# A change to a kernel

A Trainium2 kernel in Tile. Each change is traced through the code before it is run; then its result is given, and at the end why.

## The inputs

From the reference program:

~~~python
D_MODEL = 2048
BATCH = 1
SEQ = 256
DEPTH = 1
SB_HEADS = 8
SB_HEAD_DIM = 128
SB_WIDTH = SB_HEADS * SB_HEAD_DIM
SB_BLOCK = 128
SSD_D_INNER = 2048
SSD_HEAD_DIM = 64
SSD_HEADS = SSD_D_INNER // SSD_HEAD_DIM
SSD_GROUPS = 8
SSD_HEADS_PER_GROUP = SSD_HEADS // SSD_GROUPS
SSD_STATE = 128
SSD_CONV = 4
SSD_CHUNK = 256
SSD_CONV_CH = SSD_D_INNER + 2 * SSD_GROUPS * SSD_STATE
MEM_LEN = 256
MEM_HEADS = 4
MEM_HEAD_DIM = 256
MEM_WIDTH = MEM_HEADS * MEM_HEAD_DIM
N_BRANCHES = 3
NORM_EPS = 1e-6
IN_SPLITS = (SB_WIDTH, SB_WIDTH, SB_WIDTH, SB_WIDTH,
             SSD_D_INNER, SSD_CONV_CH, SSD_HEADS,
             MEM_WIDTH, MEM_WIDTH,
             N_BRANCHES * D_MODEL)
IN_WIDTH = sum(IN_SPLITS)
kernel_name = 'hybrid_stickbreak_ssd_memory_gated'
_drawn_inputs = setup_inputs
def setup_inputs(seed: int = 0) -> dict:
    key = jax.random.key(seed)
    ks = jax.random.split(key, 20)
    def dense(k, fan_in, fan_out):
        return jax.random.normal(k, (DEPTH, fan_in, fan_out), jnp.float32) * fan_in ** -0.5
    def gain(k, dim):
        return 1.0 + 0.02 * jax.random.normal(k, (DEPTH, dim), jnp.float32)
    dt0 = jnp.exp(jax.random.uniform(ks[8], (DEPTH, SSD_HEADS), jnp.float32,
                                     float(np.log(1e-3)), float(np.log(1e-1))))
    dt_bias = dt0 + jnp.log(-jnp.expm1(-dt0))
    a_log = jnp.log(jax.random.uniform(ks[9], (DEPTH, SSD_HEADS), jnp.float32, 1.0, 16.0))
    return {
        'x': jax.random.normal(ks[0], (BATCH, SEQ, D_MODEL), jnp.float32),
        'mem': jax.random.normal(ks[1], (BATCH, MEM_LEN, D_MODEL), jnp.float32),
        'norm_w': gain(ks[2], D_MODEL),
        'mem_norm_w': gain(ks[3], D_MODEL),
        'w_in': dense(ks[4], D_MODEL, IN_WIDTH),
        'b_gate': 0.01 * jax.random.normal(ks[5], (DEPTH, N_BRANCHES * D_MODEL), jnp.float32),
        'conv_w': jax.random.normal(ks[6], (DEPTH, SSD_CONV, SSD_CONV_CH), jnp.float32) * SSD_CONV ** -0.5,
        'conv_b': 0.01 * jax.random.normal(ks[7], (DEPTH, SSD_CONV_CH), jnp.float32),
        'dt_bias': dt_bias,
        'a_log': a_log,
        'd_skip': 1.0 + 0.1 * jax.random.normal(ks[10], (DEPTH, SSD_HEADS), jnp.float32),
        'ssd_norm_w': gain(ks[11], SSD_D_INNER),
        'w_mem_kv': dense(ks[12], D_MODEL, 2 * MEM_WIDTH),
        'w_branch_sb': dense(ks[13], SB_WIDTH, D_MODEL),
        'w_branch_ssd': dense(ks[14], SSD_D_INNER, D_MODEL),
        'w_branch_mem': dense(ks[15], MEM_WIDTH, D_MODEL),
        'w_out': dense(ks[16], D_MODEL, D_MODEL),
        'final_norm_w': 1.0 + 0.02 * jax.random.normal(ks[17], (D_MODEL,), jnp.float32),
    }
def setup_inputs(seed=0):
    import zlib
    import numpy as np
    out = dict(_drawn_inputs(seed))
    spreads = {}
    factors = {'norm_w': 3.555,
     'mem_norm_w': 8.0,
     'b_gate': 26.698,
     'conv_b': 58.076,
     'ssd_norm_w': 48.512,
     'final_norm_w': 8.01,
     'd_skip': 8.0}
    for name, (base, spread) in spreads.items():
        noise = np.random.default_rng([zlib.crc32(name.encode()), seed]).standard_normal(out[name].shape)
        drawn = base * np.exp(spread * noise) if base else spread * noise
        out[name] = __import__('jax').numpy.asarray(drawn.astype(out[name].dtype))
    for name, factor in factors.items():
        out[name] = (out[name] * factor).astype(out[name].dtype)
    return out
~~~

## The kernel

This version passes the check below. Parts that the changes do not touch are left out, as marked.

~~~python
# ... lines 1 to 4 stand in the diff
import concourse.tile as tile
from concourse import mybir
from concourse.masks import make_identity
from concourse._compat import with_exitstack
F32 = mybir.dt.float32
F32R = mybir.dt.float32r
AF = mybir.ActivationFunctionType
ALU = mybir.AluOpType
AX = mybir.AxisListType
P = 128
D = 2048
T = 256
NKT = D // P
GW = 512
# ... lines 19 to 24 stand in the diff
MEM_HEADS = 4
SSD_GROUPS = 8
SSD_HEADS = 32
C_SBQ, C_SBK, C_SBV, C_SBZ = 0, 1024, 2048, 3072
C_SSDZ, C_XBC, C_DT = 4096, 6144, 10240
C_MEMQ, C_MEMZ, C_GATE = 10272, 11296, 12320
# ... lines 31 to 37 left out
):
    nc = tc.nc
    const = ctx.enter_context(tc.tile_pool(name="const", bufs=1))
    big = ctx.enter_context(tc.tile_pool(name="big", bufs=16))
    stage = ctx.enter_context(tc.tile_pool(name="stage", bufs=3))
    tmp = ctx.enter_context(tc.tile_pool(name="tmp", bufs=2))
    sm = ctx.enter_context(tc.tile_pool(name="sm", bufs=4))
    dram = ctx.enter_context(tc.tile_pool(name="dram", bufs=1, space=bass.MemoryType.DRAM))
    psA = ctx.enter_context(tc.tile_pool(name="psA", bufs=4, space=bass.MemoryType.PSUM))
    psB = ctx.enter_context(tc.tile_pool(name="psB", bufs=4, space=bass.MemoryType.PSUM))
    cnt = [0]
    def nm(s):
        cnt[0] += 1
        return f"{s}_{cnt[0]}"
# ... lines 52 to 60 stand in the diff
        return tmp.tile(shape, F32, tag="tq", name=nm(n), bufs=2)
    def small(shape, n="small"):
# ... lines 63 to 71 stand in the diff
    convw = const.tile([P, 4, 32], F32, name="convw")
    normw, ssdw, convb = vecs[:, 0:16], vecs[:, 16:32], vecs[:, 32:64]
    vrows_m = tb([16, P], "vrows_m")
    nc.scalar.dma_start(vrows_m, mem_norm_w.rearrange("(r c) -> r c", c=P))
    ones = const.tile([P, P], F32, name="ones")
    nc.gpsimd.memset(ones, 1.0)
    ident = const.tile([P, P], F32, name="ident")
    make_identity(nc, ident)
    mhalf = const.tile([P, 2], F32, name="mhalf")
    nc.gpsimd.memset(mhalf, -0.5)
# ... lines 82 to 92 stand in the diff
    lower = const.tile([P, P], F32, name="lower")
    nc.gpsimd.affine_select(out=lower, in_=ones, compare_op=ALU.is_ge, fill=0.0,
                            base=0, pattern=[[1, P]], channel_multiplier=-1)
    smask = const.tile([P, 3, P], F32, name="smask")
    nc.gpsimd.memset(smask, 0.0)
    for i in (0, 2):
        nc.gpsimd.affine_select(out=smask[:, i], in_=smask[:, 1], compare_op=ALU.is_gt,
                                fill=NEG, base=0, pattern=[[1, P]], channel_multiplier=-1)
    dmask = const.tile([P, P], F32, name="dmask")
# ... lines 102 to 104 left out
    dtb, arow, drow = hrow[:, 0], hrow[:, 1], hrow[:, 2]
    rs_mem = const.tile([P, 2], F32, name="rs_mem")
    rs_x = const.tile([P, 2], F32, name="rs_x")
    rbc_m = const.tile([P, T], F32, name="rbc_m")
    rbc_x = const.tile([P, T], F32, name="rbc_x")
    dts = const.tile([P, 2, SSD_HEADS], F32, name="dts")
    nac = const.tile([P, 2, SSD_HEADS], F32, name="nac")
    edge = const.tile([P, 2, SSD_HEADS], F32, name="edge")
    def rsqrt_mean(dst, ss, n, k):
        m = small([P, k], "ms")
        nc.gpsimd.tensor_scalar(m, ss, 1.0 / n, EPS, ALU.mult, ALU.add)
        nc.gpsimd.tensor_tensor(dst, m, mhalf[:, 0:k], ALU.pow)
# ... lines 117 to 127 stand in the diff
            self.lo = [slot([P, 8, T], F32R, n + "l") for _ in range(nk // 8)]
# ... lines 129 to 136 stand in the diff
                next(lane[0])
                return
# ... lines 139 to 158 stand in the diff
            raw = load_chunk(w, c0, GW, k0, kc)
            if before is not None:
                before(k0)
            wh = stage.tile([P, kc, GW], F32R, tag="wh", name=nm("wh"))
            wl = stage.tile([P, kc, GW], F32R, tag="wl", name=nm("wl"))
            split(wh, wl, raw)
            for j in range(kc):
                kt = k0 + j
                lh, ll = lhs.at(kt)
                first, last = kt == 0, kt == nk - 1
                if cols:
                    for b in range(4):
                        a = acc[b // 2][:, (b % 2) * T:(b % 2 + 1) * T]
                        bs = slice(b * P, (b + 1) * P)
                        nc.tensor.matmul(a, wh[:, j, bs], lh, start=first and b % 2 == 0,
                                         stop=False, skip_group_check=True)
                        nc.tensor.matmul(a, wh[:, j, bs], ll, start=False, stop=False,
                                         skip_group_check=True)
                        nc.tensor.matmul(a, wl[:, j, bs], lh, start=False, stop=last,
                                         skip_group_check=True)
                    continue
                for t in range(2):
                    a = acc[t]
                    tt = slice(t * P, (t + 1) * P)
                    nc.tensor.matmul(a, lh[:, tt], wh[:, j], start=first, stop=False)
# ... lines 184 to 194 stand in the diff
                nc.vector.tensor_tensor(dst[:, b0 + 2 * pr:b0 + 2 * pr + 2], acc[pr],
                                        scale.unsqueeze(1).to_broadcast([P, 2, T]), ALU.mult)
# ... lines 197 to 207 stand in the diff
                u = tq([P, 2, T], "u")
                nc.vector.tensor_tensor(u, acc[pr], scale.unsqueeze(1).to_broadcast([P, 2, T]),
                                        ALU.mult)
                bs = slice(b0 + 2 * pr, b0 + 2 * pr + 2)
                split(dst.hi[0][:, bs], dst.lo[0][:, bs], u)
        return evac
    def to_split_rows(hi, lo, c0, scales):
        def evac(acc):
            for t in range(2):
                split(hi[:, t, c0:c0 + GW], lo[:, t, c0:c0 + GW], acc[t],
                      scale=scales[:, t:t + 1])
        return evac
    def to_rows(dst, c0, scales):
        def evac(acc):
            for t in range(2):
                nc.scalar.activation(dst[:, t, c0:c0 + GW], acc[t], AF.Copy,
                                     scale=scales[:, t:t + 1])
        return evac
    def load_rows(src, n):
        rows = [slot([P, D], F32, n) for _ in range(2)]
        def part(c0, c1):
            for t in range(2):
                nc.sync.dma_start(rows[t][:, c0:c1], src[t * P:(t + 1) * P, c0:c1])
        return rows, part
    def rows_to_cols(rows, dst, w, k0):
        ps = bank([P, 2, T], "xt")
        for j in range(2):
# ... lines 235 to 251 stand in the diff
    mrows, mload = load_rows(mem, "mrows")
    xrows, xload = load_rows(x, "xrows")
    ss_m = const.tile([P, 2, 4], F32, name="ss_m")
    ss_x = const.tile([P, 2, 4], F32, name="ss_x")
# ... lines 256 to 377 stand in the diff
        for kt in range(NKT):
            for i, part in enumerate(hT.at(kt)):
                nc.tensor.matmul(acc, wd2[:, kt].rearrange("p a b -> p (a b)"), part,
                                 start=(kt + i == 0), stop=(kt == NKT - 1 and i == 1))
            if kt % 4 == 3:
                yield
        dT = tq([64, T], "dT")
        nc.vector.tensor_tensor(dT, acc, rbc_x[0:64], ALU.mult)
        yield
        acc = bank([P, 2, SSD_HEADS], "dtr")
        for t in range(2):
            nc.tensor.matmul(acc[:, t], dT[:, t * P:(t + 1) * P], fold, start=True, stop=True)
        yield
        w = t4([P, 8, 2, SSD_HEADS], "dtw")
        xv, ab, den, r, z, po, adt = (w[:, i] for i in range(7))
        nc.vector.tensor_tensor(xv, acc, dtb.unsqueeze(1).to_broadcast([P, 2, SSD_HEADS]),
# ... lines 394 to 402 stand in the diff
        nc.vector.tensor_tensor(r, r, ab, ALU.mult)
        nc.vector.tensor_tensor(z, r, r, ALU.mult)
        nc.vector.tensor_scalar(po, z, 2.0 / 19.0, 2.0 / 17.0, ALU.mult, ALU.add)
        for k in range(15, 0, -2):
            nc.vector.tensor_tensor(po, po, z, ALU.mult)
            nc.vector.tensor_scalar(po, po, 2.0 / k, None, ALU.add)
            if k % 4 == 3:
                yield
        nc.vector.tensor_tensor(po, po, r, ALU.mult)
        nc.vector.scalar_tensor_tensor(dts.rearrange("p a b -> p (a b)"),
                                       xv.rearrange("p a b -> p (a b)"), 0.0,
                                       po.rearrange("p a b -> p (a b)"), ALU.max, ALU.add)
        nc.vector.tensor_tensor(adt, dts, av.unsqueeze(1).to_broadcast([P, 2, SSD_HEADS]),
                                ALU.mult)
        yield
        ps = bank([P, 3, SSD_HEADS], "acps")
# ... lines 419 to 440 stand in the diff
    for g in range(2):
        gemm(hT, NKT, w_in, C_SBQ + g * GW, to_cols(qS, 4 * g, rbc_x), cols=True)
    for g in range(2):
        gemm(hT, NKT, w_in, C_SBK + g * GW, to_cols(kS, 4 * g, rbc_x), cols=True)
# ... lines 445 to 451 stand in the diff
        nc.tensor.matmul(lg[:, 0:256], kS[:, h, 0:P], qS[:, h], start=True, stop=True)
        nc.tensor.matmul(lg[:, 256:384], kS[:, h, P:T], qS[:, h, P:T], start=True, stop=True)
        yield
# ... lines 455 to 465 stand in the diff
        cu = bank([P, 3 * P], "scu")
        nc.tensor.matmul(cu[:, 0:128], upper, sp[:, 0:128], start=True, stop=True)
        nc.tensor.matmul(cu[:, 128:256], upper, sp[:, 128:256], start=True, stop=False)
        nc.tensor.matmul(cu[:, 128:256], ones, sp[:, 256:384], start=False, stop=True)
# ... lines 470 to 477 stand in the diff
                         skip_group_check=True)
        nc.tensor.matmul(po[:, P:T], vS[:, 1, hs], lm[:, 256:384], start=False, stop=True,
                         skip_group_check=True)
        yield
        o = tq([P, T], "so")
# ... lines 483 to 490 stand in the diff
            for t in range(2):
                nc.scalar.activation(zD[t][:, c0:c0 + GW], acc[t], AF.Copy,
                                     scale=rs_x[:, t:t + 1])
        return evac
    for g in range(4):
        gemm(hT, NKT, w_in, C_SSDZ + g * GW, z_evac(g * GW))
# ... lines 497 to 531 stand in the diff
        cs = slice(g * T, (g + 1) * T)
        xp = bank([P, 2, T], "xp")
        for b in range(2):
            i = 2 * g + b
# ... lines 536 to 543 stand in the diff
        xs = tb([P, 2, T], "xs")
        xe = tq([P, 3, P], "xe")
# ... lines 546 to 590 stand in the diff
    def ssd_cols(g):
        if not oD:
            oD.append(Cols(NKT, "oD"))
        ot = bank([P, 2, T], "dot")
        for b in range(2):
# ... lines 596 to 609 stand in the diff
        ps = bank([P, 2, T], "mt")
        for j in range(2):
# ... lines 612 to 626 stand in the diff
        def evac(acc):
            for t in range(2):
                if br == 0:
                    nc.vector.tensor_tensor(merged[t][:, cs], acc[t], sig[:, t], ALU.mult)
                else:
                    nc.vector.tensor_tensor(sig[:, t], acc[t], sig[:, t], ALU.mult)
# ... lines 633 to 646 stand in the diff
            sig = t4([P, 2, GW], "sig")
            gemm(hT, NKT, w_in, C_GATE + g0 + g * GW, gate_evac(g0 + g * GW, sig))
            gemm(src, nk, wb, g * GW, branch_evac(br, g, sig))
    yo = [slot([P, D], F32, "yo") for _ in range(2)]
    fw = slot([P, D], F32, "fw")
    nc.scalar.dma_start(fw, final_norm_w.partition_broadcast(P))
    ssy = const.tile([P, 2, 5], F32, name="ssy")
    msy = const.tile([P, 2], F32, name="msy")
    def out_half(t, g, acc, xr):
        cs = slice(g * GW, (g + 1) * GW)
        nc.vector.tensor_tensor(yo[t][:, cs], acc, xr, ALU.add)
        junk = tq([P, GW], "junk")
        nc.scalar.activation(junk, yo[t][:, cs], AF.Square, accum_out=ssy[:, t, g:g + 1])
        nc.gpsimd.tensor_tensor(yo[t][:, cs], yo[t][:, cs], fw[:, cs], ALU.mult)
        if g == 2:
            s1 = small([P, 1], "fs")
            nc.vector.tensor_reduce(s1, ssy[:, t, 0:3], AX.X, ALU.add)
            nc.vector.tensor_scalar(msy[:, t:t + 1], s1, 1.0 / D, EPS, ALU.mult, ALU.add)
    def last_half(t, acc, xr):
        for i in range(2):
            cs = slice(3 * GW + i * T, 3 * GW + (i + 1) * T)
            ps = slice(i * T, (i + 1) * T)
            nc.vector.tensor_tensor(yo[t][:, cs], acc[:, ps], xr[:, ps], ALU.add)
            junk = tq([P, T], "junk")
            nc.scalar.activation(junk, yo[t][:, cs], AF.Square,
                                 accum_out=ssy[:, t, 3 + i:4 + i])
            nc.gpsimd.tensor_scalar(msy[:, t:t + 1], ssy[:, t, 3 + i:4 + i], 1.0 / D,
                                    msy[:, t:t + 1], ALU.mult, ALU.add)
        rs = small([P, 1], "frs")
        nc.gpsimd.tensor_tensor(rs, msy[:, t:t + 1], mhalf[:, 0:1], ALU.pow)
        cs = slice(3 * GW, D)
        nc.vector.tensor_tensor(yo[t][:, cs], yo[t][:, cs], fw[:, cs], ALU.mult)
        for c0, c1, eng, dma in ((0, 512, nc.vector, nc.sync), (512, 896, nc.scalar, nc.scalar),
                                 (896, 1408, nc.vector, nc.sync),
                                 (1408, 1664, nc.scalar, nc.scalar),
                                 (1664, 2048, nc.vector, nc.sync)):
# ... lines 683 to 693 left out
    def out_evac(g):
        xr = x_chunk(g)
        def evac(acc):
            for t in range(2):
                out_half(t, g, acc[t], xr[:, t])
        return evac
    for g in range(3):
        gemm(mT[0], NKT, w_out, g * GW, out_evac(g))
    g = 3
    xr = x_chunk(g)
    his, los = [], []
    for k0 in range(0, NKT, KC):
        if k0 % 4 == 0:
            his.append(slot([P, 4, GW], F32R, "wlh"))
# ... lines 708 to 713 stand in the diff
        for kt in range(NKT):
            lh, ll = mT[0].at(kt)
            wh, wl = his[kt // 4][:, kt % 4], los[kt // 4][:, kt % 4]
            nc.tensor.matmul(acc, lh[:, tt], wh, start=(kt == 0), stop=False)
            nc.tensor.matmul(acc, lh[:, tt], wl, start=False, stop=False)
            nc.tensor.matmul(acc, ll[:, tt], wh, start=False, stop=(kt == NKT - 1))
# ... lines 720 to 724 left out
def kernel(**inputs):
# ... lines 726 to 730 left out
    for name in _INS:
# ... lines 732 to 735 left out
        args.append(nc.dram_tensor(f"in_{name}_dram", a.shape, mybir.dt.from_np(a.dtype),
# ... lines 737 to 742 left out
~~~

## The check

Each version is built for the chip and then run in the instruction-level simulator with its race detector on. The run must end, and the outputs must be finite and agree with the reference within bounds. A version can fail by a data race, a semaphore race, a deadlock, NaN or inf, wrong values, a read of memory that it has not written, or a refusal by the build. The simulator fills memory that was never written with NaN and refuses most reads of bytes that still belong to an earlier tile. Tile gives a tile its slot at its first write; tiles of one tag take their slots in the order in which the code first writes them, while other ready work may be reordered; a deadlock over slots is found when the kernel is built.

## Change 1, to the kernel above

~~~diff
--- before.py
+++ after.py
@@ -1,4 +1,4 @@
-import math
+import heapq
 from collections import deque
 from contextlib import ExitStack
 import concourse.bass as bass
@@ -19,6 +19,8 @@
 KC = 2
 EPS = 1e-6
 RAWB = 4
+LATE = 3
+STAT = []
 WARM = 8
 NEG = -1.0e30
 SB_HEADS = 8
@@ -52,9 +54,9 @@
     def slot(shape, dt=F32, n="slot"):
         return big.tile(shape, dt, tag="slot", name=nm(n))
     def t4(shape, n="t4"):
-        return tmp.tile(shape, F32, tag="t4", name=nm(n), bufs=3)
+        return tmp.tile(shape, F32, tag="t4", name=nm(n), bufs=2)
     def ta(shape, n):
-        return tmp.tile(shape, F32, tag="ta", name=nm(n), bufs=3)
+        return tmp.tile(shape, F32, tag="ta", name=nm(n), bufs=4)
     def tb(shape, n, dt=F32):
         return tmp.tile(shape, dt, tag="tb", name=nm(n), bufs=4)
     def tq(shape, n):
@@ -63,9 +65,7 @@
         return sm.tile(shape, F32, tag="small", name=nm(n), bufs=12)
     def bank(shape, n="bank"):
         return psB.tile(shape, F32, tag="bank", name=nm(n))
-    pinned = [True]
-    def pin(ins):
-        return tc.keep_in_program_order(ins) if pinned[0] else ins
+    ctx.enter_context(tc.manual_schedule())
     nc.scalar.preload_act_table_set("silu_and_others")
     memw = const.tile([P, 16], F32, name="memw")
     vecs = const.tile([P, 64], F32, name="vecs")
@@ -82,11 +82,13 @@
     fold = const.tile([64, 32], F32, name="fold")
     nc.gpsimd.tensor_tensor(fold, ident[0:64, 0:32], ident[0:64, 32:64], ALU.add)
     warm = bank([P, P], "warm")
-    for _ in range(WARM):
-        nc.tensor.matmul(warm, ones, ones, start=True, stop=True)
+    def keep_warm(n):
+        for _ in range(n):
+            nc.tensor.matmul(warm, ones, ones, start=True, stop=True)
+    keep_warm(WARM)
     vp = bank([P, 16], "vp")
-    pin(nc.tensor.transpose(vp, vrows_m, ident[0:16, 0:16]))
-    pin(nc.vector.tensor_copy(memw, vp))
+    nc.tensor.transpose(vp, vrows_m, ident[0:16, 0:16])
+    nc.vector.tensor_copy(memw, vp)
     upper = const.tile([P, P], F32, name="upper")
     nc.gpsimd.affine_select(out=upper, in_=ones, compare_op=ALU.is_gt, fill=0.0,
                             base=0, pattern=[[-1, P]], channel_multiplier=1)
@@ -117,11 +119,11 @@
     def split(hi, lo, src, scale=None):
         h32 = hi.bitcast(F32)
         if scale is None:
-            pin(nc.scalar.activation(hi, src, AF.Copy))
-            pin(nc.vector.tensor_tensor(lo, src, h32, ALU.subtract))
+            nc.scalar.activation(hi, src, AF.Copy)
+            nc.vector.tensor_tensor(lo, src, h32, ALU.subtract)
         else:
-            pin(nc.scalar.activation(hi, src, AF.Copy, scale=scale))
-            pin(nc.vector.scalar_tensor_tensor(lo, src, scale, h32, ALU.mult, ALU.subtract))
+            nc.scalar.activation(hi, src, AF.Copy, scale=scale)
+            nc.vector.scalar_tensor_tensor(lo, src, scale, h32, ALU.mult, ALU.subtract)
     class Cols:
         def __init__(self, nk, n):
             self.hi = [slot([P, 8, T], F32R, n + "h") for _ in range(nk // 8)]
@@ -129,8 +131,11 @@
         def at(self, kt):
             return self.hi[kt // 8][:, kt % 8], self.lo[kt // 8][:, kt % 8]
     lanes = [deque(), deque()]
-    post = deque()
-    turn = [0]
+    late = []
+    now = [0]
+    def defer(fn, chunks=LATE):
+        cnt[0] += 1
+        heapq.heappush(late, (now[0] + chunks, cnt[0], fn))
     def advance(lane):
         while lane:
             try:
@@ -139,20 +144,27 @@
             except StopIteration:
                 lane.popleft()
     def pump():
-        turn[0] += 1
-        if post:
-            post.popleft()()
-        advance(lanes[turn[0] % 2])
+        now[0] += 1
+        while late and late[0][0] <= now[0]:
+            heapq.heappop(late)[2]()
+        advance(lanes[now[0] % 2])
+    def finish():
+        while lanes[0] or lanes[1]:
+            STAT.append(now[0])
+            for lane in lanes:
+                advance(lane)
     def drain():
-        while lanes[0] or lanes[1] or post:
+        while lanes[0] or lanes[1] or late:
+            STAT.append(now[0])
             pump()
+    def silu(a, chunks=LATE):
+        defer(lambda: nc.scalar.activation(a, a, AF.Silu), chunks)
     def load_chunk(w, c0, width, k0, kc):
         raw = stage.tile([P, kc, width], F32, tag="raw", name=nm("raw"), bufs=RAWB)
         nc.sync.dma_start(
             raw, w[k0 * P:(k0 + kc) * P, c0:c0 + width].rearrange("(k p) n -> p k n", p=P))
         return raw
-    def gemm(lhs, nk, w, c0, evac, cols=False, before=None, pumps=True,
-             sizes=None):
+    def gemm(lhs, nk, w, c0, evac, cols=False, before=None, sizes=None):
         acc = [psA.tile([P, GW], F32, tag="acc", name=nm("acc")) for _ in range(2)]
         k0 = 0
         for kc in sizes or [KC] * (nk // KC):
@@ -184,11 +196,10 @@
                     nc.tensor.matmul(a, lh[:, tt], wl[:, j], start=False, stop=False)
                     nc.tensor.matmul(a, ll[:, tt], wh[:, j], start=False, stop=last)
             k0 += kc
-            if pumps:
-                pump()
+            pump()
         if cols:
             acc = [a.rearrange("p (b t) -> p b t", t=T) for a in acc]
-        evac(acc)
+        defer(lambda: evac(acc))
     def to_cols(dst, b0, scale):
         def evac(acc):
             for pr in range(2):
@@ -197,11 +208,15 @@
         return evac
     def spread(dst, rs):
         dg = tq([P, 2, P], "dg")
+        for t in range(2):
+            nc.vector.tensor_scalar(dg[:, t], ident, rs[:, t:t + 1], None, ALU.mult)
+        yield
         ps = bank([P, T], "rbc")
         for t in range(2):
-            nc.vector.tensor_scalar(dg[:, t], ident, rs[:, t:t + 1], None, ALU.mult)
             nc.tensor.matmul(ps[:, t * P:(t + 1) * P], ones, dg[:, t], start=True, stop=True)
+        yield
         nc.vector.tensor_copy(dst, ps)
+        yield
     def to_split_cols(dst, b0, scale):
         def evac(acc):
             for pr in range(2):
@@ -235,17 +250,19 @@
             for t in range(2):
                 nc.tensor.transpose(ps[:, j, t * P:(t + 1) * P],
                                     rows[t][:, (k0 + j) * P:(k0 + j + 1) * P], ident)
-        for j in range(2):
-            hi, lo = dst.at(k0 + j)
-            split(hi, lo, ps[:, j], scale=w[:, k0 + j:k0 + j + 1])
+        def rest():
+            for j in range(2):
+                hi, lo = dst.at(k0 + j)
+                split(hi, lo, ps[:, j], scale=w[:, k0 + j:k0 + j + 1])
+        return rest
     def row_squares(rows, ss, q):
         for t in range(2):
             junk = tq([P, 512], "junk")
-            pin(nc.scalar.activation(junk, rows[t][:, q * 512:(q + 1) * 512], AF.Square,
-                                     accum_out=ss[:, t, q:q + 1]))
+            nc.scalar.activation(junk, rows[t][:, q * 512:(q + 1) * 512], AF.Square,
+                                     accum_out=ss[:, t, q:q + 1])
     def row_scales(dst, ss):
         s1 = small([P, 2], "s1")
-        pin(nc.vector.tensor_reduce(s1, ss, AX.X, ALU.add))
+        nc.vector.tensor_reduce(s1, ss, AX.X, ALU.add)
         rsqrt_mean(dst, s1, D, 2)
     memT = Cols(NKT, "memT")
     hT = Cols(NKT, "hT")
@@ -256,122 +273,72 @@
     kT = Cols(8, "kT")
     vh = slot([P, 2, 1024], F32R, "vh")
     vl = slot([P, 2, 1024], F32R, "vl")
-    def before0(k0):
-        if k0 % 2:
-            return
-        if k0 == 0:
-            mload(2 * P, 4 * P)
-            mload(4 * P, 8 * P)
-        elif k0 in (2, 4):
-            mload((k0 + 2) * 2 * P, (k0 + 4) * 2 * P)
-        rows_to_cols(mrows, memT, memw, k0)
-    def mem_scales(acc):
-        row_scales(rs_mem, ss_m)
-        to_split_rows(vh, vl, 0, rs_mem)(acc)
-        spread(rbc_m, rs_mem)
-    def x_steps():
-        ps = bank([P, P], "cwp")
-        vrows_a = tb([P, P], "vrows_a")
-        vrows_b = tb([64, P], "vrows_b")
+    rest0 = []
+    vrows_a = tb([P, P], "vrows_a")
+    vrows_b = tb([64, P], "vrows_b")
+    def vec_loads():
         nc.sync.dma_start(vrows_b[0:16], norm_w.rearrange("(r c) -> r c", c=P))
         nc.sync.dma_start(vrows_b[16:32], ssd_norm_w.rearrange("(r c) -> r c", c=P))
         nc.sync.dma_start(vrows_b[32:64], conv_b.rearrange("(r c) -> r c", c=P))
         nc.sync.dma_start(vrows_a, conv_w.rearrange("j (r c) -> (j r) c", c=P))
         for i, v in enumerate((dt_bias, a_log, d_skip)):
             nc.sync.dma_start(hrow[:, i], v.partition_broadcast(P))
-        yield
+    def before0(k0):
+        if k0 == 0:
+            rest = rows_to_cols(mrows, memT, memw, 0)
+            keep_warm(WARM)
+            rest()
+            mload(2 * P, 4 * P)
+        elif k0 == 1:
+            mload(4 * P, 8 * P)
+        else:
+            rest0.pop()()
+            if k0 in (2, 6):
+                mload((k0 + 6) * P, (k0 + 10) * P)
+        if k0 > 0 and k0 < 14:
+            rest0.append(rows_to_cols(mrows, memT, memw, k0 + k0 % 2 + 2 * (k0 % 2 == 0)))
+        if k0 == 6:
+            vec_loads()
+        if k0 >= 8:
+            xload((k0 - 8) * T, (k0 - 6) * T)
+    def x_steps():
+        ps = bank([P, P], "cwp")
         nc.tensor.transpose(ps, vrows_a, ident)
+        ps2 = bank([P, 64], "vecp")
+        nc.tensor.transpose(ps2, vrows_b, ident[0:64, 0:64])
+        yield
         nc.vector.tensor_copy(convw.rearrange("p a b -> p (a b)"), ps)
-        ps = bank([P, 64], "vecp")
-        nc.tensor.transpose(ps, vrows_b, ident[0:64, 0:64])
-        nc.vector.tensor_copy(vecs, ps)
-        yield
-        for k0 in range(0, NKT, 2):
-            rows_to_cols(xrows, hT, normw, k0)
-            if k0 >= 8:
-                row_squares(xrows, ss_x, (k0 - 8) // 2)
+        nc.vector.tensor_copy(vecs, ps2)
+        lanes[1].append(x_pairs(2))
+        yield from x_pairs(0)
+        row_scales(rs_x, ss_x)
+        yield
+        yield from spread(rbc_x, rs_x)
+    def x_pairs(k1):
+        rest = None
+        for k0 in range(k1, NKT, 4):
+            if rest:
+                rest()
+            rest = rows_to_cols(xrows, hT, normw, k0)
+            if k0 in (4, 6, 8, 10):
+                row_squares(xrows, ss_x, (k0 - 4) // 2)
             yield
-        row_scales(rs_x, ss_x)
-        spread(rbc_x, rs_x)
+        rest()
+        yield
     mload(0, 2 * P)
     def later(acc):
         for q in range(4):
-            post.append(lambda q=q: row_squares(mrows, ss_m, q))
-        post.append(lambda: mem_scales(acc))
-    gemm(memT, NKT, w_mem_kv, 1024, later, before=before0, pumps=False,
+            defer(lambda q=q: row_squares(mrows, ss_m, q), q)
+        defer(lambda: row_scales(rs_mem, ss_m), 3)
+        defer(lambda: to_split_rows(vh, vl, 0, rs_mem)(acc), 5)
+        defer(lambda: lanes[1].appendleft(spread(rbc_m, rs_mem)), 5)
+    gemm(memT, NKT, w_mem_kv, 1024, later, before=before0,
          sizes=[1, 1] + [2] * 7)
-    pinned[0] = False
-    for q in range(4):
-        xload(q * 512, (q + 1) * 512)
     lanes[0].append(x_steps())
     gemm(memT, NKT, w_mem_kv, 1024 + GW, to_split_rows(vh, vl, GW, rs_mem))
     for g in range(2):
         gemm(memT, NKT, w_mem_kv, g * GW, to_split_cols(kT, 4 * g, rbc_m), cols=True)
-    drain()
-    wdt = tb([P, NKT, SSD_HEADS], "wdt")
-    nc.sync.dma_start(wdt, w_in[:, C_DT:C_DT + SSD_HEADS].rearrange("(k p) n -> p k n", p=P))
-    wd2 = tmp.tile([P, NKT, 2, SSD_HEADS], F32R, tag="t4", name=nm("wd2"), bufs=3)
-    split(wd2[:, :, 0], wd2[:, :, 1], wdt)
-    qM = Cols(8, "qM")
-    zM = slot([P, 8, T], F32, "zM")
-    zS = slot([P, 8, T], F32, "zS")
-    for g in range(2):
-        gemm(hT, NKT, w_in, C_MEMQ + g * GW, to_split_cols(qM, 4 * g, rbc_x), cols=True)
-    for dst, c0 in ((zM, C_MEMZ), (zS, C_SBZ)):
-        for g in range(2):
-            gemm(hT, NKT, w_in, c0 + g * GW, to_cols(dst, 4 * g, rbc_x), cols=True)
-    for z in (zM, zS):
-        for q in range(2):
-            ins = nc.scalar.activation(z[:, 4 * q:4 * q + 4], z[:, 4 * q:4 * q + 4], AF.Silu)
-    with tc.issue_after(ins.ins):
-        explog = nc.scalar.preload_act_table_set("natural_log_exp_and_others")
-    oM = Cols(8, "oM")
-    def mem_head(h):
-        lg = bank([P, 2, T], "mlg")
-        for t in range(2):
-            for d in range(2):
-                qh, ql = (a[:, t * P:(t + 1) * P] for a in qM.at(2 * h + d))
-                kh, kl = kT.at(2 * h + d)
-                nc.tensor.matmul(lg[:, t], qh, kh, start=(d == 0), stop=False)
-                nc.tensor.matmul(lg[:, t], qh, kl, start=False, stop=False)
-                nc.tensor.matmul(lg[:, t], ql, kh, start=False, stop=(d == 1))
-        yield
-        mx = small([P, 2], "mx")
-        nc.vector.tensor_reduce(mx, lg, AX.X, ALU.max)
-        nmx = small([P, 2], "nmx")
-        nc.vector.tensor_scalar(nmx, mx, -1.0 / 16.0, None, ALU.mult)
-        pr = ta([P, 2, T], "mpr")
-        sums = small([P, 2], "sums")
-        with tc.issue_after(explog.ins):
-            for t in range(2):
-                nc.scalar.activation(pr[:, t], lg[:, t], AF.Exp, bias=nmx[:, t:t + 1],
-                                     scale=1.0 / 16.0, accum_out=sums[:, t:t + 1])
-        rec = small([P, 2], "rec")
-        nc.vector.reciprocal(rec, sums)
-        for t in range(2):
-            nc.vector.tensor_scalar(pr[:, t], pr[:, t], rec[:, t:t + 1], None, ALU.mult)
-        yield
-        pp = bank([P, 2, T], "mpp")
-        for m in range(2):
-            for t in range(2):
-                nc.tensor.transpose(pp[:, m, t * P:(t + 1) * P], pr[:, t, m * P:(m + 1) * P],
-                                    ident)
-        ph = tb([P, 2, T], "mph", F32R)
-        pl = tb([P, 2, T], "mpl", F32R)
-        split(ph, pl, pp)
-        yield
-        po = bank([P, 2, T], "mpo")
-        for d in range(2):
-            for m in range(2):
-                cs = slice(h * T + d * P, h * T + (d + 1) * P)
-                nc.tensor.matmul(po[:, d], vh[:, m, cs], ph[:, m], start=(m == 0), stop=False)
-                nc.tensor.matmul(po[:, d], vh[:, m, cs], pl[:, m], start=False, stop=False)
-                nc.tensor.matmul(po[:, d], vl[:, m, cs], ph[:, m], start=False, stop=(m == 1))
-        yield
-        o = tq([P, 2, T], "mo")
-        nc.vector.tensor_tensor(o, po, zM[:, 2 * h:2 * h + 2], ALU.mult)
-        split(oM.hi[0][:, 2 * h:2 * h + 2], oM.lo[0][:, 2 * h:2 * h + 2], o)
-        yield
+    finish()
     acT = dram.tile([SSD_HEADS, T], F32, name="acT")
     def dt_steps():
         acc = bank([64, T], "dtp")
@@ -394,9 +361,8 @@
                                 ALU.add)
         av = w[:, 7, 0]
         nc.scalar.activation(ab, xv, AF.Abs)
-        with tc.issue_after(explog.ins):
-            nc.scalar.activation(ab, ab, AF.Exp, scale=-1.0)
-            nc.scalar.activation(av, arow, AF.Exp)
+        nc.scalar.activation(ab, ab, AF.Exp, scale=-1.0)
+        nc.scalar.activation(av, arow, AF.Exp)
         yield
         nc.vector.tensor_scalar(den, ab, 2.0, None, ALU.add)
         nc.vector.reciprocal(r, den)
@@ -419,22 +385,90 @@
         nc.tensor.matmul(ps[:, 0], lower, adt[:, 0], start=True, stop=True)
         nc.tensor.matmul(ps[:, 1], lower, adt[:, 1], start=True, stop=True)
         nc.tensor.matmul(ps[:, 2], ones, adt[:, 0], start=True, stop=True)
+        yield
         nc.vector.tensor_copy(nac, ps[:, 0:2])
         nc.vector.tensor_tensor(edge[:, 0], nac[:, 0], ps[:, 2], ALU.subtract)
         nc.vector.tensor_scalar(edge[:, 1], nac[:, 1], -1.0, None, ALU.mult)
-        with tc.issue_after(explog.ins):
-            nc.scalar.activation(edge, edge, AF.Exp)
+        nc.scalar.activation(edge, edge, AF.Exp)
         yield
         pt = bank([SSD_HEADS, T], "act")
         for t in range(2):
             nc.tensor.transpose(pt[:, t * P:(t + 1) * P], nac[:, t], ident)
+        yield
         at = tq([SSD_HEADS, T], "at")
         nc.vector.tensor_scalar(at, pt, -1.0, None, ALU.mult)
         nc.scalar.dma_start(acT, at)
         yield
-    lanes[0].append(dt_steps())
-    for h in range(MEM_HEADS):
-        lanes[1 - h % 2].append(mem_head(h))
+    wdt = tb([P, NKT, SSD_HEADS], "wdt")
+    nc.sync.dma_start(wdt, w_in[:, C_DT:C_DT + SSD_HEADS].rearrange("(k p) n -> p k n", p=P))
+    wd2 = tmp.tile([P, NKT, 2, SSD_HEADS], F32R, tag="t4", name=nm("wd2"), bufs=2)
+    def start_dt():
+        split(wd2[:, :, 0], wd2[:, :, 1], wdt)
+        lanes[0].append(dt_steps())
+    defer(start_dt, 4)
+    qM = Cols(8, "qM")
+    zM = slot([P, 8, T], F32, "zM")
+    zS = slot([P, 8, T], F32, "zS")
+    for g in range(2):
+        gemm(hT, NKT, w_in, C_MEMQ + g * GW, to_split_cols(qM, 4 * g, rbc_x), cols=True)
+    for dst, c0 in ((zM, C_MEMZ), (zS, C_SBZ)):
+        for g in range(2):
+            gemm(hT, NKT, w_in, c0 + g * GW, to_cols(dst, 4 * g, rbc_x), cols=True)
+    oM = Cols(8, "oM")
+    def mem_head(h):
+        lg = bank([P, 2, T], "mlg")
+        for t in range(2):
+            for d in range(2):
+                qh, ql = (a[:, t * P:(t + 1) * P] for a in qM.at(2 * h + d))
+                kh, kl = kT.at(2 * h + d)
+                nc.tensor.matmul(lg[:, t], qh, kh, start=(d == 0), stop=False)
+                nc.tensor.matmul(lg[:, t], qh, kl, start=False, stop=False)
+                nc.tensor.matmul(lg[:, t], ql, kh, start=False, stop=(d == 1))
+        yield
+        mx = small([P, 2], "mx")
+        nc.vector.tensor_reduce(mx, lg, AX.X, ALU.max)
+        nmx = small([P, 2], "nmx")
+        nc.vector.tensor_scalar(nmx, mx, -1.0 / 16.0, None, ALU.mult)
+        pr = ta([P, 2, T], "mpr")
+        sums = small([P, 2], "sums")
+        for t in range(2):
+            nc.scalar.activation(pr[:, t], lg[:, t], AF.Exp, bias=nmx[:, t:t + 1],
+                                 scale=1.0 / 16.0, accum_out=sums[:, t:t + 1])
+        rec = small([P, 2], "rec")
+        nc.vector.reciprocal(rec, sums)
+        for t in range(2):
+            nc.vector.tensor_scalar(pr[:, t], pr[:, t], rec[:, t:t + 1], None, ALU.mult)
+        yield
+        pp = bank([P, 2, T], "mpp")
+        for m in range(2):
+            for t in range(2):
+                nc.tensor.transpose(pp[:, m, t * P:(t + 1) * P], pr[:, t, m * P:(m + 1) * P],
+                                    ident)
+        yield
+        ph = tb([P, 2, T], "mph", F32R)
+        pl = tb([P, 2, T], "mpl", F32R)
+        split(ph, pl, pp)
+        yield
+        po = bank([P, 2, T], "mpo")
+        for d in range(2):
+            for m in range(2):
+                cs = slice(h * T + d * P, h * T + (d + 1) * P)
+                nc.tensor.matmul(po[:, d], vh[:, m, cs], ph[:, m], start=(m == 0), stop=False)
+                nc.tensor.matmul(po[:, d], vh[:, m, cs], pl[:, m], start=False, stop=False)
+                nc.tensor.matmul(po[:, d], vl[:, m, cs], ph[:, m], start=False, stop=(m == 1))
+        yield
+        o = tq([P, 2, T], "mo")
+        nc.vector.tensor_tensor(o, po, zM[:, 2 * h:2 * h + 2], ALU.mult)
+        split(oM.hi[0][:, 2 * h:2 * h + 2], oM.lo[0][:, 2 * h:2 * h + 2], o)
+        yield
+    def start_mem():
+        nc.scalar.preload_act_table_set("natural_log_exp_and_others")
+        for h in range(MEM_HEADS):
+            lanes[1 - h % 2].append(mem_head(h))
+    for z in (zM, zS):
+        for q in range(2):
+            silu(z[:, 4 * q:4 * q + 4])
+    defer(start_mem)
     qS = slot([P, 8, T], F32, "qS")
     kS = slot([P, 8, T], F32, "kS")
     vS = slot([P, 2, 1024], F32, "vS")
@@ -445,7 +479,6 @@
     for g in range(2):
         gemm(hT, NKT, w_in, C_SBV + g * GW, to_rows(vS, g * GW, rs_x))
     oS = Cols(8, "oS")
-    sb_last = []
     def sb_head(h):
         hs = slice(h * P, (h + 1) * P)
         lg = bank([P, 3 * P], "slg")
@@ -455,11 +488,12 @@
         lm = ta([P, 3 * P], "lm")
         nc.vector.scalar_tensor_tensor(lm, lg, 128.0 ** -0.5,
                                        smask.rearrange("p a b -> p (a b)"), ALU.mult, ALU.add)
+        yield
         sp = tb([P, 3 * P], "sp")
         nc.scalar.activation(sp, lm, AF.Abs)
-        with tc.issue_after(explog.ins):
-            nc.scalar.activation(sp, sp, AF.Exp, scale=-1.0)
-            nc.scalar.activation(sp, sp, AF.Ln, bias=ones[:, 0:1])
+        nc.scalar.activation(sp, sp, AF.Exp, scale=-1.0)
+        nc.scalar.activation(sp, sp, AF.Ln, bias=ones[:, 0:1])
+        yield
         nc.vector.scalar_tensor_tensor(sp, lm, 0.0, sp, ALU.max, ALU.add)
         nc.gpsimd.tensor_tensor(lm, lm, sp, ALU.subtract)
         yield
@@ -470,8 +504,8 @@
         nc.tensor.matmul(cu[:, 256:384], upper, sp[:, 256:384], start=True, stop=True)
         yield
         nc.vector.tensor_tensor(lm, lm, cu, ALU.subtract)
-        with tc.issue_after(explog.ins):
-            sb_last.append(nc.scalar.activation(lm, lm, AF.Exp))
+        yield
+        nc.scalar.activation(lm, lm, AF.Exp)
         yield
         po = bank([P, T], "spo")
         nc.tensor.matmul(po, vS[:, 0, hs], lm[:, 0:256], start=True, stop=False,
@@ -483,8 +517,10 @@
         nc.vector.tensor_tensor(o, po, zS[:, h], ALU.mult)
         split(oS.hi[0][:, h], oS.lo[0][:, h], o)
         yield
-    for h in range(SB_HEADS):
-        lanes[h % 2].append(sb_head(h))
+    def start_sb():
+        for h in range(SB_HEADS):
+            lanes[h % 2].append(sb_head(h))
+    defer(start_sb)
     zD = [slot([P, D], F32, "zD") for _ in range(2)]
     def z_evac(c0):
         def evac(acc):
@@ -497,35 +533,26 @@
     cT = [slot([P, 8, T], F32, "cT") for _ in range(4)]
     def conv_evac(g):
         def evac(acc):
-            for pr in range(2):
-                u2 = tq([P, 2, T], "cu")
-                nc.vector.tensor_tensor(u2, acc[pr], rbc_x.unsqueeze(1).to_broadcast([P, 2, T]),
-                                        ALU.mult)
-                for b in range(2):
-                    post.append(lambda i=4 * g + 2 * pr + b, u=u2[:, b]: taps(u, i))
-        def taps(u, i):
+            for b in range(4):
+                defer(lambda b=b: taps(acc[b // 2][:, b % 2], 4 * g + b), 2 * b)
+        def taps(src, i):
+            u = tq([P, T], "cu")
+            nc.vector.tensor_tensor(u, src, rbc_x, ALU.mult)
             a = cT[i // 8][:, i % 8]
-            nc.scalar.activation(a, u, AF.Identity, bias=convb[:, i:i + 1],
-                                 scale=convw[:, 3, i:i + 1])
+            nc.vector.tensor_scalar(a, u, convw[:, 3, i:i + 1], convb[:, i:i + 1], ALU.mult,
+                                    ALU.add)
             for s in range(1, 4):
                 nc.vector.scalar_tensor_tensor(a[:, s:T], u[:, 0:T - s],
                                                convw[:, 3 - s, i:i + 1], a[:, s:T],
                                                ALU.mult, ALU.add)
         return evac
-    def silu(a):
-        while len(sb_last) < SB_HEADS:
-            yield
-        with tc.issue_after(sb_last[-1].ins):
-            nc.scalar.activation(a, a, AF.Silu)
-        yield
+    waiting = [zD[i // 2][:, (i % 2) * 1024:(i % 2 + 1) * 1024] for i in range(4)]
     for i, g in enumerate((4, 5, 6, 7, 0, 1, 2, 3)):
         gemm(hT, NKT, w_in, C_XBC + g * GW, conv_evac(g), cols=True)
-        if i < 4:
-            lanes[i % 2].append(silu(zD[i // 2][:, (i % 2) * 1024:(i % 2 + 1) * 1024]))
-    while post:
-        pump()
-    for g in (4, 5, 6, 7, 0, 1, 2, 3):
-        lanes[g % 2].append(silu(cT[g // 2][:, 4 * (g % 2):4 * (g % 2) + 4]))
+        waiting.append(cT[g // 2][:, 4 * (g % 2):4 * (g % 2) + 4])
+        if i >= 4:
+            for j in range(3):
+                silu(waiting.pop(0), 10 if not waiting else 1 + j)
     oD = []
     def ssd_group(g):
         heads = slice(4 * g, 4 * g + 4)
@@ -536,8 +563,12 @@
             for t in range(2):
                 nc.tensor.transpose(xp[:, t, b * P:(b + 1) * P],
                                     cT[i // 8][:, i % 8, t * P:(t + 1) * P], ident)
-        d = t4([P, 4, 2, P], "dec")
-        nc.sync.dma_start(d.rearrange("p h q t -> p h (q t)"), acT[heads].partition_broadcast(P))
+        dec = []
+        for h0 in (4 * g, 4 * g + 2):
+            d = ta([P, 2, 2, P], "dec")
+            nc.scalar.dma_start(d.rearrange("p h q t -> p h (q t)"),
+                                acT[h0:h0 + 2].partition_broadcast(P))
+            dec.append(d)
         yield
         xn = tb([P, 2, T], "xn")
         nc.scalar.activation(xn, xp, AF.Copy)
@@ -546,45 +577,52 @@
         by_head = lambda a: a.rearrange("p (h c) -> p h c", c=64)
         wide = lambda a: a[:, heads].unsqueeze(2).to_broadcast([P, 4, 64])
         xoff = xe[:, 0:2].rearrange("p a b -> p (a b)")
+        for i, d in enumerate(dec):
+            d4 = d.rearrange("p h q t -> p (h q) t")
+            nc.gpsimd.tensor_tensor(d4, d4, dmask.unsqueeze(1).to_broadcast([P, 4, P]), ALU.add)
+            for q in range(2):
+                h2 = slice(4 * g + 2 * i, 4 * g + 2 * i + 2)
+                nc.gpsimd.tensor_tensor(d[:, :, q], d[:, :, q],
+                                        nac[:, q, h2].unsqueeze(2).to_broadcast([P, 2, P]),
+                                        ALU.add)
         for t in range(2):
             nc.gpsimd.tensor_tensor(by_head(xs[:, t]), by_head(xn[:, t]), wide(dts[:, t]),
                                     ALU.mult)
             nc.gpsimd.tensor_tensor(by_head(xn[:, t]), by_head(xn[:, t]), wide(drow), ALU.mult)
         nc.gpsimd.tensor_tensor(by_head(xoff), by_head(xs[:, 0]), wide(edge[:, 0]), ALU.mult)
-        d8 = d.rearrange("p h q t -> p (h q) t")
-        nc.gpsimd.tensor_tensor(d8, d8, dmask.unsqueeze(1).to_broadcast([P, 8, P]), ALU.add)
-        for q in range(2):
-            nc.gpsimd.tensor_tensor(d[:, :, q], d[:, :, q],
-                                    nac[:, q, heads].unsqueeze(2).to_broadcast([P, 4, P]),
-                                    ALU.add)
         cb = bank([P, 4, P], "cb")
         bT, cTT = cT[2], cT[3]
         nc.tensor.matmul(cb[:, 0:2], bT[:, g, 0:P], cTT[:, g], start=True, stop=True)
         nc.tensor.matmul(cb[:, 2], bT[:, g, P:T], cTT[:, g, P:T], start=True, stop=True)
         yield
         nc.scalar.activation(xe[:, 2], cb[:, 1], AF.Copy)
-        nc.scalar.activation(d, d, AF.Exp)
-        yield
-        nc.vector.tensor_tensor(d, d, cb[:, 0:3:2].unsqueeze(1).to_broadcast([P, 4, 2, P]),
-                                ALU.mult)
+        for d in dec:
+            nc.scalar.activation(d, d, AF.Exp)
+        yield
+        for d in dec:
+            nc.vector.tensor_tensor(d, d, cb[:, 0:3:2].unsqueeze(1).to_broadcast([P, 2, 2, P]),
+                                    ALU.mult)
         yield
         y = bank([P, 2, T], "y")
         for e in range(4):
             xc = slice(e * 64, (e + 1) * 64)
             for q in range(2):
-                nc.tensor.matmul(y[:, q, xc], d[:, e, q], xs[:, q, xc], start=True, stop=True)
+                nc.tensor.matmul(y[:, q, xc], dec[e // 2][:, e % 2, q], xs[:, q, xc], start=True, stop=True)
         off = bank([P, T], "off")
         nc.tensor.matmul(off, xe[:, 2], xoff, start=True, stop=True)
         yield
         nc.vector.tensor_tensor(by_head(xoff), by_head(off), wide(edge[:, 1]), ALU.mult)
-        nc.gpsimd.tensor_tensor(xn[:, 1], xn[:, 1], xoff, ALU.add)
+        nc.vector.tensor_tensor(xn[:, 1], xn[:, 1], xoff, ALU.add)
         nc.vector.tensor_tensor(xn, y, xn, ALU.add)
         ss = small([P, 2], "gss")
         for t in range(2):
-            nc.gpsimd.tensor_tensor(xn[:, t], xn[:, t], zD[t][:, cs], ALU.mult)
+            nc.vector.tensor_tensor(xn[:, t], xn[:, t], zD[t][:, cs], ALU.mult)
+        yield
+        for t in range(2):
             nc.scalar.activation(xs[:, t], xn[:, t], AF.Square, accum_out=ss[:, t:t + 1])
         rs = small([P, 2], "grs")
         rsqrt_mean(rs, ss, T, 2)
+        yield
         for t in range(2):
             nc.scalar.activation(zD[t][:, cs], xn[:, t], AF.Copy, scale=rs[:, t:t + 1])
         yield
@@ -596,14 +634,17 @@
             c = (2 * g + b) * P
             for t in range(2):
                 nc.tensor.transpose(ot[:, b, t * P:(t + 1) * P], zD[t][:, c:c + P], ident)
+        yield
         for b in range(2):
             hi, lo = oD[0].at(2 * g + b)
             split(hi, lo, ot[:, b], scale=ssdw[:, 2 * g + b:2 * g + b + 1])
         yield
-    for i in range(SSD_GROUPS):
-        lanes[i % 2].append(ssd_group(i))
-    for i in range(SSD_GROUPS):
-        lanes[i % 2].append(ssd_cols(i))
+    def start_ssd():
+        for i in range(SSD_GROUPS):
+            lanes[i % 2].append(ssd_group(i))
+        for i in range(SSD_GROUPS):
+            lanes[i % 2].append(ssd_cols(i))
+    defer(start_ssd, 4)
     merged = [slot([P, D], F32, "merged") for _ in range(2)]
     mT = []
     def merged_cols(k0):
@@ -612,15 +653,15 @@
             for t in range(2):
                 nc.tensor.transpose(ps[:, j, t * P:(t + 1) * P],
                                     merged[t][:, (k0 + j) * P:(k0 + j + 1) * P], ident)
-        split(mT[0].hi[k0 // 8][:, k0 % 8:k0 % 8 + 2], mT[0].lo[k0 // 8][:, k0 % 8:k0 % 8 + 2],
-              ps)
+        defer(lambda: split(mT[0].hi[k0 // 8][:, k0 % 8:k0 % 8 + 2],
+                            mT[0].lo[k0 // 8][:, k0 % 8:k0 % 8 + 2], ps), 2)
     def gate_evac(c0, sig):
         nc.scalar.dma_start(sig[:, 0], b_gate[c0:c0 + GW].partition_broadcast(P))
         def evac(acc):
             for t in (1, 0):
                 nc.vector.scalar_tensor_tensor(sig[:, t], acc[t], rs_x[:, t:t + 1], sig[:, 0],
                                                ALU.mult, ALU.add)
-            nc.scalar.activation(sig, sig, AF.Sigmoid)
+            defer(lambda: nc.scalar.activation(sig, sig, AF.Sigmoid), 1)
         return evac
     def branch_evac(br, g, sig):
         cs = slice(g * GW, (g + 1) * GW)
@@ -633,14 +674,13 @@
                     nc.gpsimd.tensor_tensor(merged[t][:, cs], merged[t][:, cs], sig[:, t],
                                             ALU.add)
             if br == 2:
-                post.append(lambda: None)
                 for pr in range(2):
-                    post.append(lambda pr=pr: merged_cols(4 * g + 2 * pr))
+                    defer(lambda pr=pr: merged_cols(4 * g + 2 * pr), 1)
         return evac
     branches = ((4096, oM, 8, w_branch_mem), (0, oS, 8, w_branch_sb), (2048, None, 16, w_branch_ssd))
     for br, (g0, src, nk, wb) in enumerate(branches):
         if br == 2:
-            drain()
+            finish()
             mT.append(Cols(NKT, "mT"))
             src = oD[0]
         for g in range(4):
@@ -708,6 +748,7 @@
             los.append(slot([P, 4, GW], F32R, "wll"))
         raw = load_chunk(w_out, g * GW, GW, k0, KC)
         split(his[-1][:, k0 % 4:k0 % 4 + KC], los[-1][:, k0 % 4:k0 % 4 + KC], raw)
+    drain()
     for t in range(2):
         acc = psA.tile([P, GW], F32, tag="acc", name=nm("acc"))
         tt = slice(t * P, (t + 1) * P)
~~~

### Trace

1. Hunks, in order.
   - Imports: `math` goes and `heapq` comes; `LATE = 3` and `STAT` are new.
   - Tags: `t4` goes from 3 to 2 bufs, `ta` from 3 to 4; `tq` keeps `bufs=2`.
   - `pin` is replaced by `tc.manual_schedule()`; `keep_warm` wraps the warm matmuls.
   - `split` loses its pins.
   - `post` becomes a heap `late` keyed on `now`; `finish` and the deferring `silu` are new.
   - `gemm` always pumps and defers its evac by 3 chunks.
   - `spread` becomes a generator; `rows_to_cols` returns its second half.
   - The start (`before0`, `x_steps`, `x_pairs`, `later`) is rewritten.
   - `dt_steps` and `mem_head` move, gain yields and lose `issue_after`.
   - `sb_head` is cut finer; `start_sb` is deferred.
   - Conv taps run from PSUM, one `tq` tile per block; the silus are deferred.
   - `ssd_group` takes two `ta` tiles, has more yields, and starts from `start_ssd` at +4.
   - Merge, gate and `drain` timings move.

2. Do transposes of mem read loaded columns? The k0 values are 0, 1, 2, 4, …, 14. At k0=1 the pair at 2 is transposed, loaded by `mload(2 * P, 4 * P)` at k0=0. At k0=2 the pair at 4 is taken, under `mload(4 * P, 8 * P)`. At 6 the pair at 8 is taken, loaded at k0=2. At 12 the pair at 14 is taken, loaded at k0=6. `rest0.pop()()` splits each pair before its matmuls. `xload` covers 0–512 at k0=8 up to 1536–2048 at k0=14. These line up.

3. First chunks, by `now`. The first gemm has 9 chunks, so `now`=9 at its end, and `later` fires at 12. It defers mem squares to 12, 13, 14, 15, `row_scales(rs_mem, ss_m)` to 15 (later cnt than q=3), and the split and `lanes[1].appendleft(spread(rbc_m, rs_mem))` to 17. The accumulators are read at 17, the last pump of the second gemm, before the third gemm reuses those banks. That order holds.

4. Does `row_scales(rs_x, ss_x)` come after all four x squares? `x_pairs(0)` does q=0 at k0=4 and q=2 at k0=8; `x_pairs(2)` in lane 1 does q=1 at 6 and q=3 at 10. Lane 0 moves on even `now`:
   - 10: transposes; 12: copies, the append to lane 1, k0=0.
   - 13: lane 1, k0=2. 14: k0=4, q=0. 15: k0=6, q=1. 16: k0=8, q=2.
   - 17: late work runs first, so `spread` is put in front of lane 1 and its first step runs.
   - 18: k0=12. 19: spread step 2. 20: last `rest()`, yield. 21: spread step 3.
   - 22: `row_scales(rs_x, ss_x)`.
   - 23: spread ends and k0=10 resumes, with `row_squares(xrows, ss_x, 3)`.

   So the reduce at 22 is issued before the only writer of `ss_x[:, :, 3]`. The printed declaration is a bare `const.tile`, with no memset shown. In program order this reads unwritten bytes. This is a finding for a run, if the build gets that far.

5. Conv accumulators. With a gemm ending at e, taps run at e+3, e+5, e+7, e+9. The next-but-one gemm issues its first matmuls before pump e+9, and its second `acc` wants the slot tap b=3 still reads. Is it a cycle? The tap's multiply is on VectorE; ahead of it stands only that chunk's weight split, which needs no blocked matmul. Program order per engine lets the tap run and release the bank. By itself this need not stop, if order is kept per engine; the printed lines do not show more of the builder.

6. Silu after taps? For conv gemms ending e_0…e_7, 8 apart: g=4 and g=5 are activated after e_5; g=6, 7, 0 at e_6+1..3; g=1 at e_7+1; g=2 at e_7+2, its last tap being at e_6+9 = e_7+1; g=3 at e_7+10, its last tap at e_7+9. Each comes after its taps. Groups 6 and 7, the readers of g=3, are far down their lanes.

7. The `tq` tag has two slots. Who holds them near e_7? `finish()` leaves `now`=33 (9+8+16). Then come 2 mem-q, 4 z, 6 sb, 4 zD and 8 conv gemms: 24×8=192, so e_7=225. `start_sb` fires at 33+96+3=132; four heads a lane, nine turns each, two pumps a turn, end near 204. The lanes are empty at 229, when `start_ssd` fires. Taps of the last conv gemm run at 228, 230, 232, 234.
   - 229: lane 1, group 1 step 1. 230: tap 1, then lane 0, group 0 step 1.
   - 231: group 1 step 2, which writes `xoff`, inside `xe`: slot A.
   - 232: tap 2 takes and frees slot B; then group 0 step 2 writes its `xe` into B.
   - 233: group 1 step 3.
   - 234: late work first: tap 3, `u = tq([P, T], "cu")`, a third tile of the tag.

8. Can either `xe` be released before that tap? `xe` is read by the `off` matmul in step 5 and rewritten and read in step 6 by `nc.vector.tensor_tensor(by_head(xoff), ...)` and the add into `xn[:, 1]`. Group 1 reaches step 6 at 239 and group 0 at 240. Step 6 and the earlier step-4 multiplies of `d` are VectorE work, behind the tap's first multiply on the same queue. The Trainium skill's PSUM page states that VectorE's queue is strict FIFO. The tap waits for an `xe` release, and the release waits for VectorE instructions behind the tap. The cycle closes provided `manual_schedule()` keeps the written order; the removal of `keep_in_program_order` and `issue_after` points that way. The slot allocator meets this at build.

9. Other tags. `tb`: each lane holds at most two tiles (`xn`+`xs`, or `ph`+`pl`), four in all. `ta`: two `dec` tiles a lane, four in all. `t4`: `sig` of g+1 takes the slot of g-1, whose evac ran at the third chunk of gate gemm g. These fit.

10. Operands: the new VectorE adds read SBUF, taps read one PSUM tensor, and GpSimd adds stay in SBUF. These are legal. `oM` and `oS` are complete before their branch gemms, by the counts in step 7.

11. Weighing. Two faults stand: the `ss_x` column read before its writer (step 4), which shows only in a run, and the `tq` cycle (step 8), found by the build before any run. The forecast is a deadlock over `tq` slots at build; should the builder reorder around it, the unwritten read follows.

Verdict before the run: it deadlocks (chance of passing: 3 in 100).

### Result

The version deadlocked.

~~~text
DeadlockException: Deadlock detected!
Tile cu_1088_7411 (needed by I-7412, InstTensorTensor from kernel.py::540) is waiting for a slot of tag 'tq' of pool 'tmp' (bufs=2); all of that tag's slots are held by xe_1069_7313, xe_1077_7355.
Tile raw_1110_7526 (needed by I-7527, InstDMACopy from kernel.py::164) is waiting for a slot of tag 'raw' of pool 'stage' (bufs=4); all of that tag's slots are held by raw_1089_7420, raw_1092_7441, raw_1096_7463, raw_1105_7497.
Tile acc_1084_7392 (needed by I-7402, InstMatmult from kernel.py::195) is waiting for a slot of tag 'acc' of pool 'psA' (bufs=4); all of that tag's slots are held by acc_1034_7162, acc_1035_7163, acc_1083_7391, acc_993_6890.
If the tiles on a line above must be live at the same time, raise bufs= for their tag or give some of them another tag.
  line 780, in kernel: with tile.TileContext(nc) as tc:
~~~

## Trying a fix

Step 8 found the deadlock: `cu_1088_7411` waits for tag `tq` (bufs=2), held by `xe_1069_7313` and `xe_1077_7355`; the `raw` and `acc` lines follow from it. A third slot is needed. Step 4's early reduce of `ss_x` is mended too, by keeping every x square in `x_pairs(0)`.

~~~diff
--- before.py
+++ after.py
@@ -61,5 +61,5 @@
         return tmp.tile(shape, dt, tag="tb", name=nm(n), bufs=4)
     def tq(shape, n):
-        return tmp.tile(shape, F32, tag="tq", name=nm(n), bufs=2)
+        return tmp.tile(shape, F32, tag="tq", name=nm(n), bufs=3)
     def small(shape, n="small"):
         return sm.tile(shape, F32, tag="small", name=nm(n), bufs=12)
@@ -321,6 +321,6 @@
                 rest()
             rest = rows_to_cols(xrows, hT, normw, k0)
-            if k0 in (4, 6, 8, 10):
-                row_squares(xrows, ss_x, (k0 - 4) // 2)
+            if k1 == 0:
+                row_squares(xrows, ss_x, k0 // 4)
             yield
         rest()
~~~

Two lanes hold at most two `xe` tiles, so a third slot serves each tap. It adds 2 KiB per partition; the change freed 4 KiB in `t4` and spent 2 KiB in `ta`, so the total equals the old one. The four x squares now fall at pumps 12 to 18, before `row_scales` at 22. What remains is an order fault after the first deadlock, in the merge or output, though the counts of `slot` and `bank` fit. Chance of passing: 82 in 100.

The patched version passed the check.

The run confirms that with both hunks the kernel builds and gives right outputs in the simulator; the patched version was not run on a chip. The patch cures the deadlock and keeps the change's turns for the taps and the groups, giving up 2 KiB per partition of the space the change had freed. Starting the groups later at `defer(start_ssd, 4)`, past pump 234, is another place to mend by the turns of step 7, so the third slot is not the only cure; no run tried it. No run tested the `ss_x` hunk alone, so it is not proven.

## Why change 1 failed

The deciding rule is the check's statement on slots: a tile takes its slot at its first write and waits for a free one of its tag. If every holder is released only by work ordered behind the waiting write, the build stops.

In the kernel before change 1, `while post: pump()` emptied the taps before any group was queued.

The second fault, seen by the trace and not by a run, has its own rule: a reduce must be written after the writers of all the columns it reads, since a read of memory that it has not written fails the check.

On a chip. The build stops while the instructions are being ordered, so no program exists and nothing reaches a chip.

The trace in hindsight. Steps 7 and 8 decided it, and the deadlock agrees with both.

Step 8 rested on a guess, that `manual_schedule()` keeps the written order; the stop agrees with it. Step 5's doubt, whether the taps' hold on `acc` could stop the build alone, is settled by the patched version: it leaves the `acc` tag, the gemms and the turns of the taps as they were, and it builds.

Step 4's second fault, the `ss_x` reduce at 22 before `row_squares(xrows, ss_x, 3)` at 23, was never run. The patched version lacks it: with `k1 == 0` the squares fall at 12, 14, 16 and 18.

To carry over. When deferred work starts to overlap generators sharing a small tag, lay out by turn every holder's first write and last use. Then check whether the releasing instruction stands behind the waiting one, on the same engine or through a chain of waits over several engines.
